# A change to a kernel

A Trainium2 kernel in Tile. Each change is traced through the code before it is run; then its result is given, and at the end why.

## The inputs

From the reference program:

~~~python
D_MODEL = 1024
BATCH = 1
SEQ = 1024
DEPTH = 1
EXPAND = 2
D_INNER = EXPAND * D_MODEL
D_CONV = D_INNER // 2
D_RET = D_INNER - D_CONV
RET_HEADS = 4
RET_QK_DIM = 256
RET_V_DIM = D_RET // RET_HEADS
CONV_WIDTH = 31
CHUNK = 128
ROPE_BASE = 10000.0
NORM_EPS = 1e-6
N_IN = 3 * D_CONV + 2 * RET_HEADS * RET_QK_DIM + 2 * D_RET
_first_inputs = first_inputs
_narrow_inputs = first_inputs
CHUNK_2 = 64
D_MIX = D_MODEL
HEAD_DIM = 64
GROUP_W = D_MIX // 4
A_GROUPS = GROUP_W // HEAD_DIM
A_BLOCK = 128
B_HEADS = GROUP_W // HEAD_DIM
B_PREV_CHUNKS = 8
B_BAND = (B_PREV_CHUNKS + 1) * CHUNK_2
REL_CLIP = 128
C_HEADS = GROUP_W // HEAD_DIM
IDX_HEADS = 8
IDX_DIM = 64
TOPK_MAX = 256
Q_BLOCK = 128
T5_BUCKETS = 32
T5_MAX_DIST = 128
N_MEM = 256
M_HEADS = GROUP_W // HEAD_DIM
DEEPNORM_ALPHA = (2 * DEPTH) ** 0.25
DEEPNORM_BETA = (8 * DEPTH) ** -0.25
LN_EPS = 1e-5
D_IN = sum(SPLITS)
_first_inputs_2 = second_inputs
_narrow_inputs_2 = second_inputs
CHUNK_3 = 64
D_FF = 2816
def setup_inputs(seed=0):
    out = dict(first_inputs(seed))
    for name, value in second_inputs(seed + 1).items():
        if name != "x":
            out[name + "_2"] = value
    for name, value in third_inputs(seed + 2).items():
        if name != "x":
            out[name + "_3"] = value
    return out
def setup_inputs(seed=0):
    import zlib
    import numpy as np
    out = dict(_drawn_inputs(seed))
    spreads = {}
    factors = {}
    for name, (base, spread) in spreads.items():
        noise = np.random.default_rng([zlib.crc32(name.encode()), seed]).standard_normal(out[name].shape)
        drawn = base * np.exp(spread * noise) if base else spread * noise
        out[name] = __import__('jax').numpy.asarray(drawn.astype(out[name].dtype))
    for name, factor in factors.items():
        out[name] = (out[name] * factor).astype(out[name].dtype)
    return out
~~~

## The kernel

This version passes the check below. Parts that the changes do not touch are left out, as marked.

~~~python
import numpy as np
from collections import deque
from contextlib import ExitStack
import concourse.bass as bass
from concourse import mybir
F32 = mybir.dt.float32
F32R = mybir.dt.float32r
I32 = mybir.dt.int32
I8 = mybir.dt.int8
F16 = mybir.dt.float16
BF16 = mybir.dt.bfloat16
U16 = mybir.dt.uint16
# ... lines 13 to 17 left out
P = 128
T = 1024
H = 512
ALPHA = 2.0 ** 0.25
NEG = -1.0e30
def fm_slabs(w, cols=None):
    w = np.asarray(w)
    if cols is not None:
        w = w[:, cols]
    k, m = w.shape
    a = w.reshape(k // P, P, m // P, P).transpose(2, 1, 0, 3)
    return np.ascontiguousarray(a.reshape(m // P, P, k))
def tm_slabs(w, n, kg):
    w = np.asarray(w)
    k, m = w.shape
    a = w.reshape(k // (P * kg), kg, P, m // n, n).transpose(3, 0, 2, 1, 4)
    return np.ascontiguousarray(a.reshape(m // n, k // (P * kg), P, kg * n))
class Pack:
    def __init__(self):
        self.parts, self.at, self.n = [], {}, 0
    def add(self, name, arr2d):
        arr2d = np.ascontiguousarray(arr2d, dtype=np.float32)
        assert arr2d.shape[0] == P
        self.at[name] = (self.n, arr2d.shape[1])
        self.parts.append(arr2d)
        self.n += arr2d.shape[1]
# ... lines 44 to 89 left out
class K:
    def __init__(self, tc, I, packat, ctx):
        self.tc, self.nc, self.I, self.packat = tc, tc.nc, I, packat
        nc = tc.nc
        self.cp = ctx.enter_context(self.pool("cp"))
        self.wp = ctx.enter_context(self.pool("wp", 3))
        self.actp = ctx.enter_context(self.pool("actp"))
        self.dp = ctx.enter_context(tc.tile_pool(name="dp", bufs=1, space=DRAM))
        self.n = 0
        self.later = deque()
# ... lines 100 to 105 stand in the diff
        self.eps5 = self.cp.tile([P, 1], F32, tag="eps5", name="eps5")
        self.ones_ = self.cp.tile([P, P], F32, tag="ones", name="ones")
        nc.vector.memset(self.ones_, 1.0)
        nc.vector.memset(self.eps6, 1e-6)
        nc.vector.memset(self.eps5, 1e-5)
    def pool(self, name, bufs=1, space=None, side=None):
        kw = {} if space is None else {"space": space}
        return self.tc.tile_pool(name=name, bufs=bufs, side=side, reuse_waits="tile", **kw)
    def nm(self, s):
        self.n += 1
# ... lines 116 to 124 stand in the diff
    def cols(self, name, a=0, b=None):
        o, n = self.at[name]
        return self.pack[:, o + a:o + (n if b is None else b)]
    def act_half(self, h):
        return tuple(
# ... lines 130 to 150 left out
    def split(self, x, hi, lo, ehi, elo):
        nc = self.nc
        if ehi == "act":
            nc.scalar.activation(hi, x, AF.Copy)
        else:
            nc.gpsimd.tensor_scalar(hi, x, 1.0, 0.0, op0=ALU.mult, op1=ALU.add)
        e = nc.vector if elo == "dve" else nc.gpsimd
        e.tensor_tensor(lo, x, hi.bitcast(F32), op=ALU.subtract)
    def wslab(self, src):
        raw = self.wp.tile([P, 1024], F32, tag="wraw", name=self.nm("wr"), bufs=2)
        self.nc.sync.dma_start(raw, src)
        hi = self.wp.tile([P, 1024], F32R, tag="whi", name=self.nm("wh"))
        lo = self.wp.tile([P, 1024], F32R, tag="wlo", name=self.nm("wl"))
        self.split(raw, hi, lo, "act", "pool")
        return hi, lo
    def mm3(self, ps, l, r, first, last):
        mm = self.nc.tensor.matmul
        mm(ps, l[0], r[0], start=first, stop=False)
        mm(ps, l[0], r[1], start=False, stop=False)
        mm(ps, l[1], r[0], start=False, stop=last)
    def proj_fm(self, ps, w, act, n=8):
        for k in range(n):
            s = slice(k * P, (k + 1) * P)
            self.mm3(ps, (w[0][:, s], w[1][:, s]), (act[0][:, k, :], act[1][:, k, :]), k == 0, k == n - 1)
        self.tick(5.2)
        return ps
    def proj_tm(self, ps, ws, act, t):
        hf, o = t // 4, slice((t % 4) * P, (t % 4 + 1) * P)
        for kt in range(8):
            w = ws[kt // 4]
            s = slice((kt % 4) * 256, (kt % 4 + 1) * 256)
            self.mm3(ps, (act[hf][0][:, kt, o], act[hf][1][:, kt, o]), (w[0][:, s], w[1][:, s]), kt == 0, kt == 7)
        self.tick(2.6)
        return ps
    def rsqrt(self, out, src, eps, scale=1.0):
        self.nc.scalar.activation(out, src, AF.Sqrt, bias=eps, scale=scale)
# ... lines 187 to 195 left out
def ln_scales(k, pool, st, eps):
    nc = k.nc
    mv = pool.tile([P, 4], F32, tag="bnm", name=k.nm("bnm"), bufs=2)
    nc.vector.bn_aggr(mv[:, 0:2], st)
    k.rsqrt(mv[:, 2:3], mv[:, 1:2], eps)
    nc.vector.scalar_tensor_tensor(mv[:, 3:4], mv[:, 0:1], -1.0, mv[:, 2:3], op0=ALU.mult, op1=ALU.mult)
    return mv[:, 2:3], mv[:, 3:4]
class LnToAct:
# ... lines 204 to 208 left out
        self.tiles = {}
    def norm(self, pool, tok, x, st=None):
# ... lines 211 to 213 left out
        if self.scr is not None:
            nc.scalar.dma_start(self.scr[tok * P:(tok + 1) * P, :], x)
        self.tiles[tok] = x
        self.pool = pool
    def turn(self, psp, tag, half, tmp=None):
        k, nc = self.k, self.k.nc
        hi, lo = self.act[half] = k.act_half(half)
        for f in range(8):
# ... lines 222 to 226 left out
            nc.scalar.activation(hi[:, f, :], t2, AF.Copy)
            if f % 2:
                nc.gpsimd.tensor_tensor(lo[:, f, :], t2, hi[:, f, :].bitcast(F32), op=ALU.subtract)
            else:
                nc.vector.tensor_tensor(lo[:, f, :], t2, hi[:, f, :].bitcast(F32), op=ALU.subtract)
# ... lines 232 to 235 left out
    def turn_second(self, pst, wide, tmp, q):
# ... lines 237 to 241 left out
        def put(o, j, x):
            nonlocal n
            n += 1
            k.split(x, o[0][:, j, :], o[1][:, j, :], "act", "dve" if n % 4 == 0 else "pool")
# ... lines 246 to 267 left out
            d = tmp()
            minus(d, part(b22, j), B21, j)
            put(T4, j, d)
def block1(k, ln_of):
    tc, nc, I = k.tc, k.nc, k.I
    col = k.col
# ... lines 274 to 279 stand in the diff
    y_scr = k.dp.tile([8, P, T], F32, tag="y_scr", name="y_scr")
    a_scr = k.dp.tile([8, P, T], F32, tag="a_scr", name="a_scr")
    g_scr = k.dp.tile([8, P, T], F32, tag="g_scr", name="g_scr")
    u = [k.act_half(0), k.act_half(1)]
    half = lambda h: slice(h * H, (h + 1) * H)
    es = ExitStack()
    hc = es.enter_context(k.pool("hc"))
    pm = es.enter_context(k.pool("pm", 3, PSUM))
    px = es.enter_context(k.pool("px", 1, PSUM))
    with k.pool("st", side="right") as st:
# ... lines 290 to 293 left out
        def matvec(m, o):
            raw = st.tile([P, 1024], F32, tag="ada", name=k.nm("ada"), bufs=4)
            nc.sync.dma_start(raw, I["adaT"][m])
            return nc.vector.tensor_tensor_reduce(raw, raw, cr, 1.0, 0.0, op0=ALU.mult, op1=ALU.add, accum_out=o)
# ... lines 298 to 306 left out
        ssum = st.tile([P, T], F32, tag="ssum", name="ssum")
        for j in range(8):
            t = st.tile([P, T], F32, tag=f"x{j}", name=k.nm("xT"))
            nc.sync.dma_start(t, I["xT"][j])
            xT.append(t)
            sq = st.tile([P, T], F32, tag="sq", name=k.nm("sq"), bufs=2) if j else ssum
# ... lines 313 to 318 stand in the diff
        ws.append(k.wslab(I["w_conv"][1]))
        pss = px.tile([P, 8], F32, tag="rx", name="pss", bufs=2)
        for t in range(8):
            nc.tensor.matmul(pss[:, t:t + 1], ssum[:, t * P:(t + 1) * P], k.ones_[:, 0:1], start=True, stop=True)
        rt = st.tile([P, 8], F32, tag="rt", name="rt")
        k.rsqrt(rt, pss, k.eps6, 1.0 / 1024)
        R = st.tile([P, T], F32, tag="R", name="R")
        for h in range(2):
# ... lines 327 to 332 left out
            nc.scalar.activation(R[:, half(h)], pr, AF.Copy)
        pts = [pm.tile([P, H], F32, tag="mm", name=k.nm("pj")) for _ in range(3)]
        pts += [px.tile([P, H], F32, tag="sx", name=k.nm("pj"), bufs=3) for _ in range(3)]
        for j in range(8):
            if j:
                (nc.vector if j == 1 else nc.gpsimd).tensor_tensor(xT[j], xT[j], R, op=ALU.mult)
            if j < 6:
                mods.append(scale_shift(j + 2))
            sh, G = mods[j]
            for h in range(2):
                x = xT[j][:, half(h)]
                nc.scalar.activation(x, x, AF.Identity, bias=sh, scale=G)
                k.split(x, u[h][0][:, j, :], u[h][1][:, j, :], "act", "dve")
            s = slice(j * P, (j + 1) * P)
            for n in range(6):
                w, h = ws[n // 2], n % 2
                k.mm3(pts[n], (w[0][:, s], w[1][:, s]), (u[h][0][:, j, :], u[h][1][:, j, :]), j == 0, j == 7)
        for m in range(8):
            tc.keep_in_program_order(matvec(16 + m, gc[:, m:m + 1]))
        nc.vector.tensor_tensor(gc, gc, k.cols("ab", 16, 24), op=ALU.add)
    with es:
        hp = es.enter_context(k.pool("hp"))
# ... lines 355 to 360 left out
        def conv_pair(j, done=()):
# ... lines 362 to 364 left out
            def both(n):
# ... lines 366 to 368 left out
                else:
                    w = k.wslab(I["w_conv"][n])
                    for h in range(2):
                        yield h, unit(w, h)
            for h, ps in both(j):
                nc.scalar.activation(a[:, 30 + h * H:30 + (h + 1) * H], ps, AF.Copy)
# ... lines 375 to 394 left out
            for i in range(31):
                k.later.append((1.3, tap(i)))
        def rotary(which, hd, outs):
            ws = [k.wslab(I["w_qk"][which * 8 + hd * 2 + i]) for i in range(2)]
            for h in range(2):
                p1, p2 = unit(ws[0], h), unit(ws[1], h)
                s = half(h)
                cs, sn = rope[:, 0, s], rope[:, 1, s]
                hi = hp.tile([P, 2, H], F32R, tag=f"qk{which}h", name=k.nm("qh"), bufs=2)
                lo = hp.tile([P, 2, H], F32R, tag=f"qk{which}l", name=k.nm("ql"), bufs=2)
# ... lines 405 to 411 left out
                for i, t in ((0, t1), (1, t3)):
                    k.split(t, hi[:, i, :], lo[:, i, :], "act", "dve")
                outs.append((hi, lo))
                yield
        def head(hd):
# ... lines 417 to 427 left out
            ws = [k.wslab(I["w_v"][hd, g]) for g in range(2)]
            for t in range(8):
                ps = k.proj_tm(pm.tile([P, 256], F32, tag="mm", name=k.nm("pv")), ws, u, t)
                nc.scalar.activation(vh[:, t, :], ps, AF.Copy)
                nc.vector.tensor_tensor(vl[:, t, :], ps, vh[:, t, :].bitcast(F32), op=ALU.subtract)
            k.fill(1)
            wg = [k.wslab(I["w_rg"][hd * 2 + i]) for i in range(2)]
# ... lines 435 to 437 left out
            def S(n):
                ih, jt = steps[n]
                st = min(max(0, P * jt - H * ih), 256)
                jh, jo = jt // 4, slice((jt % 4) * P, (jt % 4 + 1) * P)
                ps = px.tile([P, H], F32, tag="sx", name=k.nm("s"), bufs=3)
                for i in range(2):
                    k.mm3(ps[:, st:], (kk[jh][0][:, i, jo], kk[jh][1][:, i, jo]),
# ... lines 445 to 450 left out
                k.split(sm[:, st:], sh[:, st:], sl[:, st:], "act", "dve")
                live[n] = (sh, sl, st)
            def Rm(n):
# ... lines 454 to 457 left out
                for vt in range(2):
                    s = slice(vt * P, (vt + 1) * P)
                    k.mm3(racc[ih][vt][:, st:], (vh[:, jt, s], vl[:, jt, s]), (sh[:, st:], sl[:, st:]),
                          jt == 0, jt == 4 * (ih + 1) - 1)
            r, q = {}, {}
            def gn_a(ih):
                r[ih] = [t2k("r"), t2k("r")]
                for i in range(2):
                    nc.scalar.activation(r[ih][i], racc[ih][i], AF.Copy)
# ... lines 467 to 516 left out
        for j in range(8):
            k.fillers.append(conv_pair(j, pts[4 * j:4 * j + 4]))
# ... lines 519 to 524 left out
    with ExitStack() as es:
        fp = es.enter_context(k.pool("fp"))
        pm = es.enter_context(k.pool("pm", 2, PSUM))
        po = es.enter_context(k.pool("po", 1, PSUM))
# ... lines 529 to 535 left out
        def conv_gates():
            for j in range(8):
                w = k.wslab(I["w_conv"][16 + j])
# ... lines 539 to 543 left out
        def row_gate():
            for n in range(2):
# ... lines 546 to 549 left out
                nc.scalar.activation(gate[:, half(n)], ps.rearrange("p a b -> p (a b)"), AF.Copy)
        def y_ret(h):
            out = []
            for j in range(8):
# ... lines 554 to 556 left out
                k.split(t, rr[:, 0, :], rr[:, 1, :], "act", "dve")
                out.append(rr)
            return out
        def out_part(pts, cb, kgs, yy, first, last):
            for n, kg in enumerate(kgs):
                w = k.wslab(I["w_out"][cb, kg])
# ... lines 563 to 565 left out
                for t in range(4):
                    o = slice(t * P, (t + 1) * P)
                    for i in range(4):
                        y = yy[kg % 2 * 4 + i]
                        ws = slice(i * 256, (i + 1) * 256)
                        k.mm3(pts[t // 2][:, t % 2, :], (y[:, 0, o], y[:, 1, o]), (w[0][:, ws], w[1][:, ws]),
# ... lines 572 to 574 left out
        k.fillers.append(conv_gates())
        d = []
        asum = lp.tile([P, T], F32, tag="as", name="asum")
        for j in range(8):
            t = fp.tile([P, T], F32, tag="d", name=k.nm("d"), bufs=8)
            nc.sync.dma_start(t, a_scr[j])
            d.append(t)
# ... lines 582 to 618 left out
        lpool = es.enter_context(k.pool("x4"))
        a = [k.act_half(0), k.act_half(1)]
        for h in range(2):
            for j in range(8):
                k.split(d[j][:, half(h)], a[h][0][:, j, :], a[h][1][:, j, :], "act", "dve")
        ln = ln_of()
        turn = None
        for h in range(2):
# ... lines 627 to 632 left out
            for j in range(8):
                w = k.wslab(I["conv_pw"][j])
# ... lines 635 to 639 left out
                k.split(g, y[:, 0, :], y[:, 1, :], "act", "dve")
                yc.append(y)
# ... lines 642 to 645 left out
            for cb in range(4):
# ... lines 647 to 652 left out
                c = slice(cb * 256, (cb + 1) * 256)
# ... lines 654 to 678 left out
def lay_block2(I):
# ... lines 680 to 688 left out
    pk.vec("b_fm", b[fm])
# ... lines 690 to 696 left out
    return pk, {
# ... lines 698 to 702 left out
        "memT": np.ascontiguousarray(mem.T.reshape(2, 4, P, 256).transpose(0, 2, 1, 3)).reshape(2, P, 1024),
        "wkm": fm_slabs(f("w_mem_kv")[0][:, :256]),
        "wvm": tm_slabs(f("w_mem_kv")[0][:, 256:], 256, 4)[0],
# ... lines 706 to 711 left out
class Attention:
# ... lines 713 to 718 left out
    def scores(self, q, kk, key0, nkb, bias):
# ... lines 720 to 727 left out
        ps = self.scp.tile([P, nbk, 512], F32, tag="sc", name=k.nm("sc"), bufs=self.sc_bufs)
        pv = ps[:, 0:nb, 0:wn]
        for b in range(nb):
            s = slice(key0 + b * wn, key0 + (b + 1) * wn)
            k.mm3(ps[:, b, 0:wn], q, (kk[0][:, s], kk[1][:, s]), True, True)
        sm = self.pool.tile([P, 4], F32, tag="sm", name=k.nm("sm"), bufs=8)
        ev = e[:, 0:w].rearrange("p (a b) -> p a b", a=nb)
        if bias is None:
            nc.vector.tensor_reduce(sm[:, 0:1], pv, axis=AX.XY, op=ALU.min)
            src = pv
        else:
            nc.vector.tensor_tensor_reduce(ev, pv, ev, 1.0, 3.0e38, op0=ALU.add, op1=ALU.min,
                                           accum_out=sm[:, 0:1])
            src = ev
        return e, ev, src, sm, nkb
    def exps(self, state):
        e, ev, src, sm, nkb = state
        self.k.nc.scalar.activation(ev, src, AF.Exp, bias=sm[:, 0:1], scale=-1.0, accum_out=sm[:, 2:3])
        return e, sm, nkb
    def turned(self, state):
# ... lines 748 to 750 left out
        for b0 in range(0, nkb, 4):
# ... lines 752 to 756 left out
            nc.scalar.activation(et[:, 0:n, :], pt[:, 0:n, :], AF.Copy)
            ets.append(et)
# ... lines 759 to 769 left out
    def run(self, units, rate):
        k, due = self.k, 0.0
        s, a, b = deque(), deque(), deque()
        def advance(most):
            if b:
                self.values(*b.popleft())
            if a:
                st, rest = a.popleft()
                b.append((self.turned(st), *rest))
            if len(s) > most:
                st, rest = s.popleft()
                a.append((self.exps(st), rest))
        for make in units:
            sa, va = make()
            s.append((self.scores(*sa), va))
# ... lines 785 to 790 left out
            k.fill(1)
            advance(0)
def block2(k, ln, op_cm, p1_cm, scr, ln_of):
    tc, nc, I = k.tc, k.nc, k.I
    mscr = k.dp.tile([T, T], F32, tag="mscr", name="mscr")
    f_scr = k.dp.tile([8, P, 384], F32, tag="f_scr", name="f_scr")
# ... lines 797 to 808 stand in the diff
    def two(t):
        return [t[:, i * 2048:(i + 1) * 2048].rearrange("p (a b) -> p a b", b=256) for i in range(2)]
    mps = ExitStack()
    mp = mps.enter_context(k.pool("mp"))
    mk = mp.tile([P, 2, 2, 256], F32R, tag="mk", name="mk")
    mv = mp.tile([P, 2, 256], F32, tag="mv", name="mv")
    pA_cm = k.pool("pmA", 1, PSUM)
    pA = pA_cm.__enter__()
    pB_cm = k.pool("pmB", 1, PSUM)
    pms = deque([pA, pB_cm.__enter__()])
# ... lines 819 to 850 stand in the diff
            for h in range(4):
                f = m1.tile([P, 384], F32, tag="f", name=k.nm("f"), bufs=8)
                rl = m1.tile([P, 257], F32, tag="rl", name=k.nm("rl"), bufs=4)
                nc.sync.dma_start(rl, I["b_relr"][h:h + 1, :].partition_broadcast(P))
                nc.gpsimd.memset(f[:, 0:127], 0.0)
                nc.gpsimd.tensor_scalar(f[:, 127:384], rl, rl[:, 0:1], -1.0, op0=ALU.subtract, op1=ALU.mult)
                src.append(f)
# ... lines 858 to 861 left out
            for h in range(4):
                ps = mmt((P, 384))
                nc.tensor.matmul(ps, t5[:, h:h + 1].to_broadcast([32, P]), oh, start=True, stop=True)
                f = m1.tile([P, 384], F32, tag="f", name=k.nm("f"), bufs=8)
                nc.scalar.activation(f, ps, AF.Copy, scale=-1.0)
                src.append(f)
            for n in range(8):
                nc.sync.dma_start(f_scr[n], src[n])
# ... lines 870 to 873 left out
    def put(dst, n, neg):
        def go(h, ps):
            if neg:
                nc.scalar.activation(dst[:, half(h)], ps, AF.Identity, bias=nb8[:, n:n + 1], scale=-0.125)
            else:
                nc.scalar.activation(dst[:, half(h)], ps, AF.Identity, bias=col("b_fm", n))
        return go
    def fm(n, sink):
        w = k.wslab(I["w2_fm"][n])
        for h in range(2):
            sink(h, k.proj_fm(mmt(), w, u[h]))
            yield
    def put_k(n, tmp, hi, lo):
        def go(h, ps):
            t = tmp[:, half(h)]
            nc.scalar.activation(t, ps, AF.Identity, bias=col("b_fm", n))
            k.split(t, hi[:, half(h)], lo[:, half(h)], "act", "pool")
        return go
    def pad_q(src, i):
        q = qpad[qn[0] % len(qpad)]
        qn[0] += 1
        for a in range(2):
            r = slice(a * 64, a * 64 + 64)
            nc.scalar.activation(q[r, a, 0, :], src[r, tok(i)], AF.Copy)
            nc.gpsimd.tensor_tensor(q[r, a, 1, :], src[r, tok(i)], q[r, a, 0, :].bitcast(F32), op=ALU.subtract)
# ... lines 899 to 903 left out
    def tm(pool, n, dst, func=None, bufs=2):
        br = row(pool, n * 256, bufs)
        ws = [k.wslab(I["w2_tm"][n, g]) for g in range(2)]
        for t in range(0, 8, 2):
            ps = mmt((P, 2, 256))
            for i in range(2):
                k.proj_tm(ps[:, i, :], ws, u, t + i)
            d = dst[:, t:t + 2, :]
            bb = br[:, None, :].to_broadcast([P, 2, 256])
            if k.later:
                nc.scalar.activation(d, ps, AF.Copy)
# ... lines 915 to 918 left out
                nc.scalar.activation(dst, dst, func)
            yield
    def spill(mixed, n):
        nc.sync.dma_start(mscr.rearrange("(t p) c -> p t c", p=P)[:, :, n * 256:(n + 1) * 256], mixed)
    ixs = ExitStack()
# ... lines 924 to 929 stand in the diff
    gens = [fm(4, put_k(4, iq[2], ikh, ikl)), fm(0, put(iq[0], 0, False)), fm(1, put(iq[1], 1, False))]
# ... lines 931 to 936 stand in the diff
        next(g)
    k.flush_later()
    op_cm.__exit__(None, None, None)
    p1_cm.__exit__(None, None, None)
    rs_ = ExitStack()
# ... lines 942 to 957 left out
    raw = ix.tile([P, 64], F32, tag="iwr", name="iwr")
    nc.sync.dma_start(raw, I["w2_iw"])
    iwh = ix.tile([P, 64], F32R, tag="iwh", name="iwh")
    iwl = ix.tile([P, 64], F32R, tag="iwl", name="iwl")
    k.split(raw, iwh, iwl, "pool", "pool")
    iwT = ix.tile([P, T], F32, tag="rl", name="iwT", bufs=2)
    for h in range(2):
        ps = mmt()
        for kt in range(8):
            s = slice(kt * 8, kt * 8 + 8)
            k.mm3(ps[0:8, :], (iwh[:, s], iwl[:, s]), (u[h][0][:, kt, :], u[h][1][:, kt, :]), kt == 0, kt == 7)
        nc.scalar.activation(iwT[0:8, half(h)], ps[0:8, :], AF.Identity, bias=col("b_iw")[0:8, :])
    ps = mmt((P, 8, 8))
    for t in range(2, 8):
        nc.tensor.transpose(ps[:, t, :], iwT[0:8, tok(t)], k.ident[0:8, 0:8])
    nc.vector.tensor_scalar(iw[:, 2:8, :], ps[:, 2:8, :], float(np.float32(8 ** -0.5)), None, op0=ALU.mult)
    g, mq = two(big())
# ... lines 975 to 977 left out
    k.fillers.append(tm(ix, 3, g, AF.Silu))
    search, masks = best_keys(k, tk, S)
    k.share = 0.8
    with k.pool("ixp", 3, PSUM) as ixp:
        for gi, grp in enumerate(KEY_GROUPS):
            for i in grp:
# ... lines 984 to 986 left out
                for pr in range(4):
                    qp = pad_q(iq[pr], i)
                    for a in range(2):
                        h = pr * 2 + a
                        ps = ixp.tile([P, 2, 512], F32, tag="ix", name=k.nm("ix"))
                        for b in range(nb):
                            s = slice(b * wn, (b + 1) * wn)
                            k.mm3(ps[:, b, 0:wn], (qp[:, a, 0, :], qp[:, a, 1, :]), (ikh[:, s], ikl[:, s]), True, True)
# ... lines 995 to 1007 left out
    with k.pool("sga") as sg, k.pool("scm", 1, PSUM) as scp, k.pool("trm", 1, PSUM) as trp:
        ug, v = two(big())
        def gating():
            wraw = sg.tile([P, 4, P], F32, tag="wsl", name="wsr")
            wh = sg.tile([P, 4, P], F32R, tag="wsh", name="wsh")
            nc.sync.dma_start(wraw, I["a_wsT"].rearrange("p (g i) -> p g i", g=4))
            nc.gpsimd.memset(wraw[64:128, :, 0:64], 0.0)
            nc.gpsimd.tensor_scalar(wh, wraw, 1.0, 0.0, op0=ALU.mult, op1=ALU.add)
            wl = sg.tile([P, 4, P], F32R, tag="wsl2", name="wsl")
            nc.gpsimd.tensor_tensor(wl, wraw, wh.bitcast(F32), op=ALU.subtract)
# ... lines 1018 to 1027 left out
            for b in range(2):
                vh = sg.tile([P, 4, 256], F32R, tag="vh", name=k.nm("vh2"))
                vl = sg.tile([P, 4, 256], F32R, tag="vl", name=k.nm("vl2"))
                for j in range(4):
# ... lines 1032 to 1036 left out
                    k.split(v[:, t, :], vh[:, j, :], vl[:, j, :], "act", "pool")
                if b == 0:
                    yield from tm(sg, 0, ug, AF.Gelu_apprx_tanh, 3)
                for g in range(4):
                    c = slice(g * 64, g * 64 + 64)
                    ps = mmt((P, 4, 64))
                    k.mm3(ps, (wh[:, g, :], wl[:, g, :]), (vh[:, :, c], vl[:, :, c]), True, True)
# ... lines 1044 to 1054 left out
        at = Attention(k, sg, scp, trp, 256, 6, 3, 3, 2)
        k.fillers.append(gating())
        def units():
            for pr in range(2):
                for i in range(8):
                    box = []
                    for a in range(2):
                        def make(pr=pr, i=i, a=a, box=box):
                            if a == 0:
                                box.append(pad_q(mq[pr], i))
                            qp, h = box[0], pr * 2 + a
                            c = slice(h * 64, h * 64 + 64)
                            return (((qp[:, a, 0, :], qp[:, a, 1, :]), (mk[:, pr, 0, :], mk[:, pr, 1, :]), 0, 2, None),
                                    (lambda b: mv[:, b, c], g[:, i, c]))
                        yield make
        at.run(units(), 0.42)
# ... lines 1071 to 1075 left out
    mask = {i: a1.tile([P, P * (i + 1)], BF16, tag=f"mk{i}", name=f"mask{i}") for i in range(8)}
# ... lines 1077 to 1081 left out
    def pair(base, pr, store):
        hi = a1.tile([P, T], F32R, tag="kh", name=k.nm("kh"), bufs=2)
        lo = a1.tile([P, T], F32R, tag="kl", name=k.nm("kl"), bufs=2)
        q = a1.tile([P, T], F32, tag="q", name=k.nm("q"), bufs=2)
        store[pr] = (hi, lo, q)
        yield from fm(base + 2 + pr, put_k(base + 2 + pr, q, hi, lo))
        yield from fm(base + pr, put(q, base + pr, True))
    sb, sc = {}, {}
    vb, gb = two(big())
# ... lines 1091 to 1098 left out
    pms.append(pA)
# ... lines 1100 to 1103 left out
    at = Attention(k, ae, scp, trp, T, 3, 3, 2, 1)
    def attention(which, pr, tiles, store, v, g):
        def one(i):
            b0 = max(0, i - 4) if which == 0 else 0
            box = []
            def make(a):
                h = pr * 2 + a
                hi, lo, q = store[pr]
                if a == 0:
                    box.append(pad_q(q, i))
# ... lines 1114 to 1129 left out
                c = slice(h * 64, h * 64 + 64)
                return (((qp[:, a, 0, :], qp[:, a, 1, :]), (hi, lo), b0 * P, i + 1 - b0, bias),
# ... lines 1132 to 1136 left out
    vc, gc = two(big())
    k.fillers.extend([tm(a1, 6, vc, None, 1), tm(a1, 7, gc, AF.Silu, 1)])
    at.run(attention(0, 0, (4, 0, 5, 1, 6, 2, 7, 3), sb, vb, gb), 0.5)
    k.drain()
    k.fillers.append(pair(9, 0, sc))
    at.run(attention(0, 1, (4, 0, 5, 1, 6, 2, 7, 3), sb, vb, gb), 0.25)
    k.drain()
    k.fillers.append(pair(9, 1, sc))
    at.run(attention(1, 0, (3, 0, 2, 1), sc, vc, gc), 0.5)
# ... lines 1146 to 1148 left out
    def turn_in(h, kt, src, pool):
        ps = pool.tile([P, H], F32, tag="tp", name=k.nm("tpm"), bufs=2)
        for t in range(4):
            nc.tensor.transpose(ps[:, tok(t)], src(t), k.ident)
        k.split(ps, m[h][0][:, kt, :], m[h][1][:, kt, :], "act", "dve")
# ... lines 1154 to 1164 left out
    k.fillers.append(turn_early())
    at.run(attention(1, 1, (3, 0, 2, 1), sc, vc, gc), 1.0)
    def rows4():
        t = big()
# ... lines 1169 to 1172 left out
    def residual(t, pool, tag, bufs=1):
# ... lines 1174 to 1178 left out
    def early():
# ... lines 1180 to 1188 left out
        yield from out_proj(k, mmt, m[0], "w2_out", range(4), lambda t, c, ps: nc.scalar.activation(h4[t][:, c], ps, AF.Copy))
# ... lines 1190 to 1194 left out
    k.fillers.append(early())
    order = [(pr, i) for i in (4, 7, 5, 6) for pr in range(2)]
    at.run((x for pr, i in order for x in attention(1, pr, (i,), sc, vc, gc)), 1.2)
# ... lines 1198 to 1202 left out
    gen = out_proj(k, mmt, m[1], "w2_out", range(4),
# ... lines 1204 to 1215 left out
    return ln2, es
def out_part(k, ps, m, ws, t, kts, first, last):
    o = slice(t * P, (t + 1) * P)
    kts = list(kts)
    for kt in kts:
        w = ws[kt // 4]
        s = slice(kt % 4 * 256, (kt % 4 + 1) * 256)
        k.mm3(ps, (m[0][:, kt, o], m[1][:, kt, o]), (w[0][:, s], w[1][:, s]),
              first and kt == kts[0], last and kt == kts[-1])
def out_proj(k, mmt, m, wname, cbs, sink):
    for cb in cbs:
        ws = [k.wslab(k.I[wname][cb, g]) for g in range(2)]
        c = slice(cb * 256, (cb + 1) * 256)
        for t in range(0, 4, 2):
            ps = mmt((P, 2, 256))
            for i in range(2):
                out_part(k, ps[:, i, :], m, ws, t + i, range(8), True, True)
# ... lines 1233 to 1236 left out
def best_keys(k, tk, S):
# ... lines 1238 to 1242 left out
    slot = {i: n for n, i in enumerate(i for g in KEY_GROUPS for i in g)}
# ... lines 1244 to 1247 left out
    def count(i, src, op, scalar, out):
        j = junk()
        nc.vector.tensor_scalar(j[:, 0:width[i]], src, scalar, 0.0, op0=op, op1=ALU.add, accum_out=out)
        return j
    def begin(gi, g):
# ... lines 1253 to 1258 left out
        for i in g:
            s, n = slot[i], float(width[i])
            nc.vector.tensor_scalar(kk[:, s:s + 1], ok[:, s:s + 1], 511.0 - n, n - 255.0, op0=ALU.mult, op1=ALU.add)
            nc.scalar.activation(S[i], S[i], AF.Copy, scale=sg[:, s:s + 1])
            nc.scalar.activation(S16[i].bitcast(BF16), S[i].bitcast(BF16)[:, 1::2], AF.Copy)
# ... lines 1264 to 1298 left out
    def end(i, mask):
# ... lines 1300 to 1303 left out
        nc.scalar.activation(S[i], S[i], AF.Copy, scale=sg[:, s:s + 1])
# ... lines 1305 to 1311 left out
    add = lambda cost, f, *a: k.later.append((cost, lambda: f(*a)))
# ... lines 1313 to 1357 left out
    }
def block3(k, ln, prev, scr, out):
    tc, nc, I = k.tc, k.nc, k.I
    half = lambda h: slice(h * H, (h + 1) * H)
    tok = lambda i: slice(i * P, (i + 1) * P)
# ... lines 1363 to 1368 stand in the diff
    pm_cm = k.pool("pm3", 2, PSUM)
    pm = pm_cm.__enter__()
    def mmt(shape=(P, H)):
        return pm.tile(list(shape), F32, tag="mm", name=k.nm("mm"))
    def fm(n, sink):
        w = k.wslab(I["w3_fm"][n])
        for h in range(2):
            sink(half(h), k.proj_fm(mmt(), w, u[h]))
            yield
    lb, olb, e0, e1 = (p3.tile([P, 4], F32, tag=t, name=t) for t in ("lb", "olb", "e0", "e1"))
    nc.vector.tensor_tensor(lb, cols("lb0"), cols("lb1"), op=ALU.max)
    nc.vector.tensor_tensor(e0, cols("lb0"), lb, op=ALU.subtract)
    nc.vector.tensor_tensor(e1, cols("lb1"), lb, op=ALU.subtract)
# ... lines 1382 to 1425 left out
    pwr = hf.tile([P, 512], F32, tag="on", name="pwr", bufs=2)
# ... lines 1427 to 1429 left out
    k.split(pwr, pwh, pwl, "pool", "pool")
    def values(n):
        v = hg.tile([P, 8, 256], F32, tag="v", name=k.nm("v3"))
        ws = [k.wslab(I["w3_i"][n, g]) for g in range(2)]
        for t in range(0, 8, 2):
            ps = mmt((P, 2, 256))
            for i in range(2):
                k.proj_tm(ps[:, i, :], ws, u, t + i)
            nc.scalar.activation(v[:, t:t + 2, :], ps, AF.Copy)
# ... lines 1439 to 1441 left out
    def pooled(g):
        x, c = ya[:, g, :], slice(g * P, (g + 1) * P)
        w = k.wslab(I["w3_fm"][g])
# ... lines 1445 to 1447 left out
        def mapped(h, hi, lo):
            ps = mmt()
            k.mm3(ps, (pwh[:, c], pwl[:, c]), (hi, lo), True, True)
            nc.scalar.activation(x[:, half(h)], ps, AF.Copy, scale=col("pool_scale3", g))
            nc.vector.tensor_copy(a[:, 16 + h * H:16 + h * H + H], x[:, half(h)])
        last = None
        for h in range(2):
            ps = k.proj_fm(mmt(), w, u[h])
# ... lines 1456 to 1458 left out
            k.split(ps, *last, "act", "dve")
# ... lines 1460 to 1466 left out
        nc.vector.tensor_tensor(hd, a[:, 16:32], cols("rcnt", g * 16, g * 16 + 16), op=ALU.mult)
# ... lines 1468 to 1470 left out
    def heads(pair, v, states, outputs):
        SC, tot = {}, {}
        for hd in pair:
            SC[hd] = hg.tile([P, 8, P], F32, tag="SC", name=k.nm("SC"), bufs=2)
            for b in range(2):
                ps = psc.tile([P, 4, P], F32, tag="sc", name=k.nm("sc"))
                for t in range(4):
                    o = tok(b * 4 + t)
# ... lines 1479 to 1484 left out
        for lev in range(7):
            h = 1 << lev
            nb = T // (2 * h)
            for hd in pair:
# ... lines 1489 to 1492 left out
                for t in range(8):
                    nc.tensor.matmul(ps[:, t, :], Kk[hd][:, tok(t)], q4[:, t * nb // 8:(t + 1) * nb // 8, 1, :],
                                     start=True, stop=True)
                if lev < 6:
                    dst = SC[hd].rearrange("p t (n two h) -> p (t n) two h", two=2, h=h)[:, :, 1, :]
                    dst = dst.rearrange("p (t n) h -> p t n h", t=8)
                    src = ps.rearrange("p t (n h) -> p t n h", h=h)
                    mv = mask[:, lev, :].rearrange("p (n h) -> p n h", h=h)[:, None]
                    nc.vector.copy_predicated(dst, mv.to_broadcast([P, 8, 64 // h, h]), src)
# ... lines 1502 to 1513 left out
        for hd in pair:
            e = slice(hd % 2 * P, (hd % 2 + 1) * P)
            kT = hg.tile([P, 7, P], F32, tag="kT", name=k.nm("kT"))
            S[hd] = hg.tile([P, 7, P], F32, tag="S", name=k.nm("S"), bufs=2)
            for n0, n1 in ((0, 4), (4, 7)):
                ps = ptp.tile([P, 4, P], F32, tag="kt", name=k.nm("kt"))
                for n in range(n0, n1):
                    nc.tensor.transpose(ps[:, n - n0, :], Kk[hd][:, tok(n)], k.ident)
                nc.scalar.activation(kT[:, n0:n1, :], ps[:, 0:n1 - n0, :], AF.Copy)
            k.fill(1)
            for n0, n1 in ((0, 4), (4, 7)):
                ps = ptp.tile([P, 4, P], F32, tag="kt", name=k.nm("st"))
# ... lines 1526 to 1534 left out
        for hd in pair:
            e = slice(hd % 2 * P, (hd % 2 + 1) * P)
            for b in range(2):
                pool, tag = (po, "o") if hd == pair[0] else (psc, "sc")
                ps = pool.tile([P, 4, P], F32, tag=tag, name=k.nm("o3"))
                for t in range(4):
                    n = b * 4 + t
                    nc.tensor.matmul(ps[:, t, :], SC[hd][:, n, :], v[:, n, e], start=True, stop=n == 0)
                    if n:
                        nc.tensor.matmul(ps[:, t, :], Q[hd][:, tok(n)], S[hd][:, n - 1, :], start=False, stop=True)
                st = hf.tile([P, 4], F32, tag="st", name=k.nm("st"), bufs=2)
                on = hf.tile([P, 4, P], F32, tag="on", name=k.nm("on"), bufs=2)
# ... lines 1547 to 1550 left out
                rows.append((hd, b, on))
# ... lines 1552 to 1557 left out
    def gated(hd, b, on):
        ps = ptp.tile([P, 4, P], F32, tag="kt", name=k.nm("ot"))
# ... lines 1560 to 1569 left out
    for g in (query(2), query(3)):
        k.fillers.append(g)
# ... lines 1572 to 1578 left out
    def split_m(h, j):
        k.split((ya if j < 4 else yo)[:, j % 4, half(h)], m[h][0][:, j, :], m[h][1][:, j, :], "act", "dve")
    def begin_out():
# ... lines 1582 to 1588 left out
        ws = [k.wslab(I["w3_out"][0, g]) for g in range(2)]
        pts = [mmt((P, 256)) for t in range(2)]
        for t in range(2):
            out_part(k, pts[t], m[0], ws, t, range(6), True, False)
        m.append((ws, pts))
    heads((2, 3), v, lambda: None, begin_out)
    ws, pts = m.pop()
# ... lines 1596 to 1605 left out
    for t in range(8):
        nc.sync.dma_start(acc[t], scr[tok(t), :])
    split_m(0, 6)
    split_m(0, 7)
    for t in range(4):
        scaled(nc.vector if t < 2 else nc.gpsimd, acc[t], g2, b2)
        k.later.append((2.6, lambda t=t: scaled(nc.vector, acc[4 + t], g2, b2)))
    for j in range(8):
        k.later.append((1.2, lambda j=j: split_m(1, j)))
# ... lines 1615 to 1618 left out
    for t in range(4):
        ps = pts[t] if t < 2 else mmt((P, 256))
        out_part(k, ps, m[0], ws, t, (6, 7) if t < 2 else range(8), t >= 2, True)
        add_to(t, slice(0, 256), ps)
    for _ in out_proj(k, mmt, m[0], "w3_out", range(1, 4), add_to):
# ... lines 1624 to 1632 left out
    gen = out_proj(k, mmt, m[1], "w3_out", range(4), add_half)
    for n in range(5):
        next(gen)
    for _ in ln.turn(ptp, "kt", 0):
# ... lines 1637 to 1646 left out
    fu = es.enter_context(k.pool("fu"))
# ... lines 1648 to 1657 left out
    def half_rows(w, b):
        ps = upt()
        slab, at = w
        for r in range(4):
            s = slice(at + r * P, at + (r + 1) * P)
            k.mm3(ps, (slab[0][:, s], slab[1][:, s]), (b[0][:, r, :], b[1][:, r, :]), r == 0, r == 3)
        return ps
    def add(o, a, b, op=ALU.add):
        nc.vector.tensor_tensor(o, a, b, op=op)
    def begin(f, w=None):
        w = w or k.wslab(I["w_up"][f])
# ... lines 1669 to 1671 left out
    def parts(pool, tag, raw, n, bufs):
        hi, lo = (pool.tile([P, n], F32R, tag=tag + x, name=k.nm(tag + x), bufs=bufs) for x in ("hi", "lo"))
        k.split(raw, hi, lo, "act", "pool")
        return hi, lo
    def weights(f):
        r1, r2 = (k.wp.tile([P, T], F32, tag="wraw", name=k.nm("wr"), bufs=2) for _ in range(2))
# ... lines 1678 to 1683 left out
        lo, hi = slice(0, H), slice(H, T)
        s1 = wx.tile([P, H], F32, tag="s1", name=k.nm("s1"))
        add(s1, r2[:, lo], r2[:, hi])
        nc.gpsimd.tensor_tensor(r2[:, lo], r1[:, lo], r2[:, lo], op=ALU.subtract)
# ... lines 1688 to 1762 left out
    def group(g):
        hi, lo = k.act_half(g % 2)
        hi, lo = (x.rearrange("p (f two) h -> p f (two h)", two=2) for x in (hi, lo))
# ... lines 1766 to 1770 left out
    def down_weights(g, n):
        at = sum(sizes[:g]) // 2
# ... lines 1773 to 1784 left out
    for g in range(len(sizes)):
        last = g == len(sizes) - 1
        if g:
            hi, lo = group(g)
        else:
            hi, lo = nxt[0]
        for n in range(2):
            ws = down_weights(g, n) if g or n else nxt[1]
            c = slice(n * H, (n + 1) * H)
            for t in range(8):
# ... lines 1795 to 1805 left out
                if last and n:
# ... lines 1807 to 1811 left out
                    else:
                        mv = accp.tile([P, 4], F32, tag="mv", name=k.nm("mv"), bufs=2)
# ... lines 1814 to 1819 left out
def lay(inputs):
    arrays, packs = {}, []
# ... lines 1822 to 1837 left out
def kernel(**inputs):
# ... lines 1839 to 1841 left out
    arrays, packat = lay(inputs)
# ... lines 1843 to 1852 left out
~~~

## The check

Each version is built for the chip and then run in the instruction-level simulator with its race detector on. The run must end, and the outputs must be finite and agree with the reference within bounds. A version can fail by a data race, a semaphore race, a deadlock, NaN or inf, wrong values, a read of memory that it has not written, or a refusal by the build. The simulator fills memory that was never written with NaN and refuses most reads of bytes that still belong to an earlier tile. Tile gives a tile its slot at its first write; tiles of one tag take their slots in the order in which the code first writes them, while other ready work may be reordered; a deadlock over slots is found when the kernel is built.

## Change 1, to the kernel above

~~~diff
--- before.py
+++ after.py
@@ -100,6 +100,7 @@
         self.credit = 0.0
         self.share = 0.0
         self.fillers = deque()
+        self.packs = {}
         self.ident = self.cp.tile([P, P], F32, tag="ident", name="ident")
         nc.scalar.dma_start(self.ident, I["ident"])
         self.eps6 = self.cp.tile([P, 1], F32, tag="eps6", name="eps6")
@@ -116,9 +117,16 @@
         return f"{s}_{self.n}"
     def load_pack(self, pool, b):
         src = self.I[f"pack{b}"]
-        self.pack = pool.tile([P, src.shape[1]], F32, tag=f"pack{b}", name=f"pack{b}")
-        self.nc.scalar.dma_start(self.pack, src)
-        self.at = self.packat[b]
+        self.packs[b] = pool.tile([P, src.shape[1]], F32, tag=f"pack{b}", name=f"pack{b}")
+        self.nc.scalar.dma_start(self.packs[b], src)
+    def second_pack(self):
+        nc = self.nc
+        self.load_pack(self.cp, 1)
+        o, n = self.packat[1]["b_fm"]
+        self.nb8 = self.cp.tile([P, n], F32, tag="nb8", name="nb8")
+        nc.gpsimd.tensor_scalar(self.nb8, self.packs[1][:, o:o + n], -0.125, 0.0, op0=ALU.mult, op1=ALU.add)
+    def use_pack(self, b):
+        self.pack, self.at = self.packs[b], self.packat[b]
     def col(self, name, j=0):
         o, n = self.at[name]
         return self.pack[:, o + j:o + j + 1]
@@ -274,6 +282,7 @@
     p1_cm = k.pool("p1", side="right")
     p1 = p1_cm.__enter__()
     k.load_pack(p1, 0)
+    k.use_pack(0)
     gc = p1.tile([P, 8], F32, tag="gc", name="gc")
     zrow = p1.tile([1, P], F32R, tag="zrow", name="zrow")
     nc.vector.memset(zrow.bitcast(F32), 0.0)
@@ -313,6 +322,7 @@
             nc.scalar.activation(sq, t, AF.Square)
             if j:
                 nc.vector.tensor_tensor(ssum, ssum, sq, op=ALU.add)
+        k.second_pack()
         mods = [scale_shift(0)]
         ws = [k.wslab(I["w_conv"][j]) for j in (0, 8)]
         mods.append(scale_shift(1))
@@ -797,12 +807,9 @@
     half = lambda h: slice(h * H, (h + 1) * H)
     tok = lambda i: slice(i * P, (i + 1) * P)
     es = ExitStack()
-    bp = es.enter_context(k.pool("bp"))
-    k.load_pack(bp, 1)
+    k.use_pack(1)
     col, cols = k.col, k.cols
-    o, n = k.at["b_fm"]
-    nb8 = bp.tile([P, n], F32, tag="nb8", name="nb8")
-    nc.gpsimd.tensor_scalar(nb8, cols("b_fm"), -0.125, 0.0, op0=ALU.mult, op1=ALU.add)
+    nb8 = k.nb8
     vg = es.enter_context(k.pool("vg"))
     def big():
         return vg.tile([P, 4096], F32, tag="vg", name=k.nm("vg"), bufs=2)
@@ -819,32 +826,33 @@
     def mmt(shape=(P, H)):
         pms.rotate(1)
         return pms[0].tile(list(shape), F32, tag="mm", name=k.nm("mm"))
-    with k.pool("m0") as m0:
-        ms = []
-        for g in range(2):
-            raw = m0.tile([P, 1024], F32, tag="mr", name=k.nm("mr"))
-            nc.sync.dma_start(raw, I["memT"][g])
-            mh = m0.tile([P, 1024], F32R, tag=f"mh{g}", name=k.nm("mh"))
-            ml = m0.tile([P, 1024], F32R, tag=f"ml{g}", name=k.nm("ml"))
-            k.split(raw, mh, ml, "act", "pool")
-            ms.append([x.rearrange("p (a b) -> p a b", b=256) for x in (mh, ml)])
-        for j in range(2):
-            w = k.wslab(I["wkm"][j])
-            ps = mmt((P, 256))
-            for kt in range(8):
-                s = slice(kt * P, (kt + 1) * P)
-                m = ms[kt // 4]
-                k.mm3(ps, (w[0][:, s], w[1][:, s]), (m[0][:, kt % 4, :], m[1][:, kt % 4, :]), kt == 0, kt == 7)
-            k.split(ps, mk[:, j, 0, :], mk[:, j, 1, :], "act", "dve")
-        ws = [k.wslab(I["wvm"][g]) for g in range(2)]
-        for t in range(2):
-            ps = mmt((P, 256))
-            for kt in range(8):
-                w, m = ws[kt // 4], ms[kt // 4]
-                s = slice((kt % 4) * 256, (kt % 4 + 1) * 256)
-                k.mm3(ps, (m[0][:, kt % 4, tok(t)], m[1][:, kt % 4, tok(t)]), (w[0][:, s], w[1][:, s]),
-                      kt == 0, kt == 7)
-            nc.scalar.activation(mv[:, t, :], ps, AF.Copy)
+    def memory():
+        with k.pool("m0") as m0:
+            ms = []
+            for g in range(2):
+                raw = m0.tile([P, 1024], F32, tag="mr", name=k.nm("mr"))
+                nc.sync.dma_start(raw, I["memT"][g])
+                mh = m0.tile([P, 1024], F32R, tag=f"mh{g}", name=k.nm("mh"))
+                ml = m0.tile([P, 1024], F32R, tag=f"ml{g}", name=k.nm("ml"))
+                k.split(raw, mh, ml, "act", "pool")
+                ms.append([x.rearrange("p (a b) -> p a b", b=256) for x in (mh, ml)])
+            for j in range(2):
+                w = k.wslab(I["wkm"][j])
+                ps = mmt((P, 256))
+                for kt in range(8):
+                    s = slice(kt * P, (kt + 1) * P)
+                    m = ms[kt // 4]
+                    k.mm3(ps, (w[0][:, s], w[1][:, s]), (m[0][:, kt % 4, :], m[1][:, kt % 4, :]), kt == 0, kt == 7)
+                k.split(ps, mk[:, j, 0, :], mk[:, j, 1, :], "act", "dve")
+            ws = [k.wslab(I["wvm"][g]) for g in range(2)]
+            for t in range(2):
+                ps = mmt((P, 256))
+                for kt in range(8):
+                    w, m = ws[kt // 4], ms[kt // 4]
+                    s = slice((kt % 4) * 256, (kt % 4 + 1) * 256)
+                    k.mm3(ps, (m[0][:, kt % 4, tok(t)], m[1][:, kt % 4, tok(t)]), (w[0][:, s], w[1][:, s]),
+                          kt == 0, kt == 7)
+                nc.scalar.activation(mv[:, t, :], ps, AF.Copy)
     def tables(Bn, T5):
         with k.pool("m1") as m1:
             src = []
@@ -924,6 +932,7 @@
     ix = ixs.enter_context(k.pool("ix"))
     ikh = ix.tile([P, T], F32R, tag="ikh", name="ikh")
     ikl = ix.tile([P, T], F32R, tag="ikl", name="ikl")
+    big()
     iqt = big()
     iq = [iqt[:, j * T:(j + 1) * T] for j in range(4)]
     u = ln.act
@@ -931,6 +940,7 @@
     with k.pool("tp0", 1, PSUM) as tp0:
         for g in gens:
             next(g)
+        memory()
         for _ in ln.turn(tp0, "tp", 1):
             pass
     for g in gens:
@@ -1363,6 +1373,7 @@
     es = ExitStack()
     p3 = es.enter_context(k.pool("p3", side="right"))
     k.load_pack(p3, 2)
+    k.use_pack(2)
     col, cols = k.col, k.cols
     hgs = ExitStack()
     hq = hgs.enter_context(k.pool("hq", side="right"))
~~~

### Trace

1. The diff, in order.
 - `__init__`: adds the dict `self.packs`; no memory.
 - `load_pack` now only allocates tag `pack{b}` and loads it. `second_pack` adds tags `pack1` and `nb8` in `cp`. `use_pack` sets `self.pack` and `self.at`.
 - `block1`: `k.use_pack(0)` after the load, and `k.second_pack()` after the `ssum` loop.
 - `block2`: pool `bp` goes, `k.use_pack(1)` comes in, and `nb8 = k.nb8`.
 - The memory projection becomes `memory()`: pool `m0`, tags `mr`, `mh0/1`, `ml0/1`, four `wslab` calls, four `mmt` tiles, writing `mk` and `mv`.
 - A bare `big()` stands before `iqt = big()`; tag `vg`, two bufs.
 - `memory()` is called between the first `next(g)` round and `ln.turn(tp0, "tp", 1)`.
 - `block3`: `k.use_pack(2)`.

2. Pack names. Does any `col` run before its pack is selected? In `block1`, `use_pack(0)` follows `load_pack(p1, 0)` and precedes `scale_shift(0)`. `second_pack` calls `load_pack(self.cp, 1)`, which leaves `self.pack` and `self.at` alone, so the later `k.cols("ab", 16, 24)` still reads pack 0. `block2` selects pack 1 and `block3` pack 2 before `col, cols = k.col, k.cols`; those are bound methods that look up `self.pack` at call time, as before. Names are in place.

3. `nb8`. `self.packs[1][:, o:o + n]` is written by the `nc.scalar.dma_start` and read by a `nc.gpsimd.tensor_scalar`, SBUF to SBUF, with shape [P, n] on both sides. Tile tracks the write and the read and places the semaphore. GpSimd touches no PSUM here. The formula `-0.125`, `0.0` is that of the removed line, and `put` reads `nb8[:, n:n + 1]` much later. Closed.

4. Space. `pack1` and `nb8` now live in `cp` through all blocks, and `m0` (4 KiB for `mr` plus four tiles of 4 KiB, 20 KiB per partition) is stacked above `ix` while `p1` and `op` are still open. The width of `pack1` and the full tag lists stand on omitted lines, so no total can be formed. Left open, with no sign of overflow.

5. The bare `big()`. It returns a tile that no line writes. A slot is given at the first write, so this tile claims none, and `iqt` is written by the `put` sinks as before. No read of it exists either. Nothing follows from it.

6. Readers of `mk` and `mv`. The first printed ones outside `memory()` are in `units()`, `mk[:, pr, 0, :]` and `mv[:, b, c]`, well after `memory()`. The order of writer and reader holds in the code.

7. Weight slots around the new call. `wp` is `self.pool("wp", 3)`. In `wslab`, `wraw` has `bufs=2`, while `whi` and `wlo` take the pool's three. The list is `gens = [fm(4, ...), fm(0, ...), fm(1, ...)]`. Inside `fm`: `w = k.wslab(...)`, then `for h in range(2): sink(h, k.proj_fm(mmt(), w, u[h])); yield`.
 - Trip 1, `next(fm(4))`: `whi` A, half 0 matmuls, then yield. A is still needed by half 1.
 - Trip 2, `next(fm(0))`: `whi` B, the same.
 - Trip 3, `next(fm(1))`: `whi` C, the same.
 All three slots of `whi`, and likewise of `wlo`, are now held by tiles whose last readers, the half 1 matmuls, are traced only in the later `for g in gens: next(g)`. Before the change only `ln.turn` stood between the rounds, and its printed lines allocate no slab; three were exactly enough.

8. `memory()` in that gap. `w = k.wslab(I["wkm"][0])` makes a fourth `whi`, D. Its first write is `nc.scalar.activation(hi, x, AF.Copy)` in `split`, and it must wait for A, B or C to be released. Slots go in code order, and each of the three has a reader still ahead: for A it is `mm(ps, l[0], r[0], ...)` of `fm(4)` at h=1.

9. Could the scheduler issue that h=1 matmul ahead of D, since it is independent data? Its stationary operand A is ready, and `u[1]` comes from `ln.turn(tp0, "tp", 1)`, which uses the separate PSUM tag `tp`. So the operands do not need `memory()`. The question is its output tile.

10. PSUM tiles. `mmt` does `pms.rotate(1)` over `pA` and `pB`, each opened with one buf, tag `mm`. `memory()` calls `mmt` four times: j=0 in pool X, j=1 in Y, t=0 in X, t=1 in Y. The next call, `fm(4)` at h=1, lands in X again. Tiles of one tag are first written in code order, so its `ps` in X follows the tiles of j=0 and t=0 in X. The first write of the j=0 tile is `k.mm3(ps, (w[0][:, s], w[1][:, s]), ...)` with `w[0]` = D.

11. The chain: D needs A's slot; A's release needs the half 1 matmuls of `fm(4)`; those need their `mm` slot in X; that slot comes only after the j=0 tile is written and evacuated; that write needs D. Taking B or C instead gives the same: `fm(0)` at h=1 lands in Y, behind the j=1 tile, and `fm(1)` at h=1 in X behind j=0. The cycle has no exit that depends on timing.

12. Does a hidden step free a slab early? Each `proj_fm` ends in `self.tick(5.2)`, which may run queued work, but that cannot advance `gens`, since those generators are only in the local list. Any slab drawn by queued work would add pressure, not relieve it. `k.flush_later()` comes after both rounds.

13. Weighing. Packs, `nb8` and the unused `vg` tile trace clean; space cannot be summed. The slot cycle on `whi` and `mm` is present on every schedule and is met while the kernel is built, before any simulated value exists. The forecast is a deadlock over slots at the first `wslab` of `memory()`.

Verdict before the run: it deadlocks (chance of passing: 4 in 100).

### Result

The version deadlocked.

~~~text
DeadlockException: Deadlock detected!
Tile wh_1124_8762 (needed by I-8764, InstActivation from kernel.py::162) is waiting for a slot of tag 'whi' of pool 'wp' (bufs=3); all of that tag's slots are held by wh_1106_8649, wh_1110_8683, wh_1114_8715.
Tile wr_1131_8826 (needed by I-8827, InstDMACopy from kernel.py::169) is waiting for a slot of tag 'wraw' of pool 'wp' (bufs=2); all of that tag's slots are held by wr_1123_8760, wr_1127_8793.
Tile ix_1196_9365 (needed by I-9366, InstMatmult from kernel.py::176) is waiting for a slot of tag 'ix' of pool 'ixp' (bufs=3); all of that tag's slots are held by ix_1190_9340, ix_1192_9347, ix_1194_9358.
If the tiles on a line above must be live at the same time, raise bufs= for their tag or give some of them another tag.
  line 1860, in kernel: with tile.TileContext(nc, schedule_with_timeline_sim=True) as tc:
~~~

## Trying a fix

Steps 7 to 11 found it: wh_1124 is the wkm slab, tag 'whi', bufs=3; wh_1106, wh_1110 and wh_1114 belong to the suspended generators. The repair tried here is to keep memory() from drawing a slab while they hold three; calling it before the first round adds no buffers.

~~~diff
--- before.py
+++ after.py
@@ -939,7 +939,7 @@
     gens = [fm(4, put_k(4, iq[2], ikh, ikl)), fm(0, put(iq[0], 0, False)), fm(1, put(iq[1], 1, False))]
     with k.pool("tp0", 1, PSUM) as tp0:
+        memory()
         for g in gens:
             next(g)
-        memory()
         for _ in ln.turn(tp0, "tp", 1):
             pass
~~~

memory() now meets no suspended generator: it keeps at most two live slabs, the wvm pair, and its four mm tiles are all copied out before the three generators draw their slabs. It still stands before the turn of half 1. Pool space is unchanged by the patch; the m0 pool above ix and the longer life of pack1 and nb8 could not be summed in the trace, since widths are left out. That, and a fault hidden by the deadlock, are the main risks. Chance of passing: 86 in 100.

The patched version passed the check.

The run confirms that the deadlock is gone and that the build fits with `m0`, `pack1` and `nb8`; it was not made on a chip. The forecast errs twice. "at most two live slabs" is only the need: with three bufs, `wkm` 1 may still be live beside the `wvm` pair. "all copied out before the three generators draw their slabs" holds in code order only: no slab's slot waits for the two copies into `mv`, while `fm(0)` and `fm(1)` need slots that hang on the `wvm` matmuls, whose `mm` tiles wait for the two `wkm` tiles to be copied out.

The patch cures the fault and gives up the place after the first round. By the counts, `memory()` would also fit after `next(gens[0])` alone, which is untested.

## Why change 1 failed

The deciding rule is the check's own: tiles of one tag are first written in code order. It binds `whi` and `mm` alike, so ready operands do not let an `h=1` matmul pass the tiles of `memory()`. Before the change the memory projection stood ahead of the first round, so its slabs had all their readers in the code before any generator of `gens` was suspended.

On a chip. The build stops while the instructions are being ordered, so no program exists and nothing reaches a chip.

The trace in hindsight. The forecast was right. Steps 7 and 8 decided it, and steps 10 and 11 add why the holders cannot run early. The four `wslab` and four `mmt` calls of step 1, the 20 KiB of step 4 and the X/Y rotation of step 10 recount correctly. Step 4 rested on left-out lines; the patched version keeps `pack1` and `nb8` in `cp` and opens the same `m0` above `ix` inside `tp0`, so its pass settles the doubt about space. Step 9 rested on the printed `tp` argument, as the body of `turn` is partly left out. The bare `big()` of step 5 is outside the repair and also stands in the patched version.

To carry over. When a block that allocates tiles moves between two rounds of suspended generators, count the tiles of each shared tag that still have readers after the block, then add the most that the block needs at once, and hold the sum against the tag's `bufs`. Check too whether the later readers need another tag's slot queued behind the block.
